# A change to a kernel

A Trainium2 kernel in raw Bass. Each change is traced through the code before it is run; then its result is given, and at the end why.

## The inputs

From the reference program:

~~~python
D_MODEL = 1024
BATCH = 1
SEQ = 512
DEPTH = 1
GLA_HEADS = 4
GLA_DK = D_MODEL // 8
GLA_DV = D_MODEL // 4
GLA_GATE_RANK = 16
GLA_TAU = 16.0
GLA_CHUNK = 64
GLA_K_WIDTH = GLA_HEADS * GLA_DK
GLA_V_WIDTH = GLA_HEADS * GLA_DV
ATT_GROUPS = ((128, 1), (512, 4), (2048, 16))
ATT_HEADS_PER_GROUP = 8
ATT_HEAD_DIM = 64
ATT_BLOCK = 128
ROT_DIM = ATT_HEAD_DIM // 4
ROPE_THETA = 500000.0
ATT_QKV_WIDTH = len(ATT_GROUPS) * ATT_HEADS_PER_GROUP * ATT_HEAD_DIM
ATT_OUT_WIDTH = ATT_HEADS_PER_GROUP * ATT_HEAD_DIM
IN_SPLIT_SIZES = (GLA_K_WIDTH, GLA_K_WIDTH, GLA_V_WIDTH, GLA_V_WIDTH, GLA_GATE_RANK,
                  ATT_QKV_WIDTH, ATT_QKV_WIDTH, ATT_QKV_WIDTH, D_MODEL, D_MODEL)
IN_WIDTH = sum(IN_SPLIT_SIZES)
N_EXPERTS = 32
TOP_K = 4
EXPERT_FF = D_MODEL
SWIGLU_LIMIT = 7.0
SWIGLU_ALPHA = 1.702
MOE_BLOCK = 128
EPS = 1e-5
kernel_name = 'hybrid_gla_dilated_attn_moe'
_drawn_inputs = setup_inputs
def setup_inputs(seed: int = 0) -> dict:
    key = jax.random.key(seed)
    ks = jax.random.split(key, 17)
    def nrm(k, shape, scale):
        return jax.random.normal(k, shape, jnp.float32) * scale
    return {
        'x': nrm(ks[0], (BATCH, SEQ, D_MODEL), 1.0),
        'norm_mix_g': 1.0 + nrm(ks[1], (DEPTH, D_MODEL), 0.02),
        'w_in': nrm(ks[2], (DEPTH, D_MODEL, IN_WIDTH), D_MODEL ** -0.5),
        'gla_gate_up': nrm(ks[3], (DEPTH, GLA_GATE_RANK, GLA_K_WIDTH), GLA_GATE_RANK ** -0.5),
        'gla_gate_bias': nrm(ks[4], (DEPTH, GLA_K_WIDTH), 0.1),
        'gla_norm_g': 1.0 + nrm(ks[5], (DEPTH, GLA_DV), 0.02),
        'w_branch_gla': nrm(ks[6], (DEPTH, GLA_V_WIDTH, D_MODEL), GLA_V_WIDTH ** -0.5),
        'w_branch_att': nrm(ks[7], (DEPTH, ATT_OUT_WIDTH, D_MODEL), ATT_OUT_WIDTH ** -0.5),
        'w_mix_out': nrm(ks[8], (DEPTH, D_MODEL, D_MODEL), D_MODEL ** -0.5),
        'norm_ffn_g': 1.0 + nrm(ks[9], (DEPTH, D_MODEL), 0.02),
        'router_w': nrm(ks[10], (DEPTH, D_MODEL, N_EXPERTS), D_MODEL ** -0.5),
        'router_b': nrm(ks[11], (DEPTH, N_EXPERTS), 0.01),
        'expert_w_gate_up': nrm(ks[12], (DEPTH, N_EXPERTS, D_MODEL, 2 * EXPERT_FF), D_MODEL ** -0.5),
        'expert_b_gate_up': nrm(ks[13], (DEPTH, N_EXPERTS, 2 * EXPERT_FF), 0.01),
        'expert_w_down': nrm(ks[14], (DEPTH, N_EXPERTS, EXPERT_FF, D_MODEL), EXPERT_FF ** -0.5),
        'expert_b_down': nrm(ks[15], (DEPTH, N_EXPERTS, D_MODEL), 0.01),
        'norm_final_g': 1.0 + nrm(ks[16], (D_MODEL,), 0.02),
    }
def setup_inputs(seed=0):
    import zlib
    import numpy as np
    out = dict(_drawn_inputs(seed))
    spreads = {}
    factors = {'expert_b_gate_up': 8.0, 'expert_b_down': 8.0, 'norm_final_g': 2.859}
    for name, (base, spread) in spreads.items():
        noise = np.random.default_rng([zlib.crc32(name.encode()), seed]).standard_normal(out[name].shape)
        drawn = base * np.exp(spread * noise) if base else spread * noise
        out[name] = jnp.asarray(drawn.astype(out[name].dtype))
    for name, factor in factors.items():
        out[name] = (out[name] * factor).astype(out[name].dtype)
    return out
~~~

## The kernel

This version passes the check below. Parts that the changes do not touch are left out, as marked.

~~~python
import math
from contextlib import ExitStack, contextmanager
import numpy as np
import concourse.bass as bass
from concourse import mybir
F32 = mybir.dt.float32
F32R = mybir.dt.float32r
I32 = mybir.dt.int32
U32 = mybir.dt.uint32
ALU = mybir.AluOpType
ACT = mybir.ActivationFunctionType
AX = mybir.AxisListType
# ... lines 13 to 38 left out
N_EXPERTS, TOP_K, FF = 32, 4, D_MODEL
# ... lines 40 to 97 left out
        self.before = self.at + self.n
# ... lines 99 to 102 left out
class Kernel:
# ... lines 104 to 120 left out
    def build(self):
        nc = self.nc
        with ExitStack() as top:
# ... lines 124 to 149 left out
            with ExitStack() as late:
# ... lines 151 to 155 left out
                with ExitStack() as moe:
# ... lines 157 to 159 left out
                    later = [self.sb(moe, f"expert_chunk_late{j}", [P, 2, self.WIDE]) for j in range(self.RING - self.GU)]
# ... lines 161 to 166 left out
                    self.chunk_loaded = [self.sem(f"expert_chunk_loaded{j}") for j in range(self.RING)]
                    first = [self.sb(moe, f"expert_chunk{j}", [P, 2, self.WIDE]) for j in range(self.GU)]
# ... lines 169 to 184 left out
                    self.moe = {n: self.sem("moe_" + n) for n in (
                        "tables_in", "weight_rows", "weights_turned", "used", "gu", "sig", "p", "act", "act_turned", "aT_out",
# ... lines 187 to 368 left out
        S = {n: self.sem("gla_" + n) for n in (
            "cleared", "kd_turned", "kd_out", "products", "masked", "updates", "state_done", "o_full", "y_squared",
            "y_means", "y_powed", "y_done", "y_turned", "y_out")}
# ... lines 372 to 838 left out
        S = {n: self.sem("att_" + n) for n in ("scores", "max_done", "exp_done", "inverted", "probs_done", "probs_turned",
                                               "probsT", "pv_done", "pair_out")}
# ... lines 841 to 1082 left out
    def mix_and_route(self, stack):
# ... lines 1084 to 1092 left out
        S = {n: self.sem("mix_" + n) for n in ("y_hi", "y_lo", "x_in", "att_gated", "added", "merged_hi", "merged_lo",
                                               "gates_ready")}
# ... lines 1095 to 1120 left out
        before = self.sb(stack, "before_r", [P, P], F32R)
# ... lines 1122 to 1135 left out
        with nc.Block() as block:
            @block.sync
            def _(sp):
# ... lines 1139 to 1163 left out
                for k in range(6):
                    self.load_gate_up(sp, k, 0, k)
# ... lines 1166 to 1170 left out
                for k in range(6, self.GU):
                    self.load_gate_up(sp, k, 0, k)
# ... lines 1173 to 1176 left out
                for b in range(NB):
                    if b == NB - 1:
                        sp.wait_ge(R["halfway"], 1)
                        for q in range(3):
                            self.load_gate_up(sp, self.body_chunk(0, q), 1, q)
# ... lines 1182 to 1186 left out
                for q in range(3, 6):
                    self.load_gate_up(sp, self.body_chunk(0, q), 1, q)
# ... lines 1189 to 1515 left out
    CHUNKS, PER_HALF, WIDE = 12, 4, 1024
    RING = 16
    GU, PER_BODY, BUFFERS = 8, 12, 4
# ... lines 1519 to 1521 left out
    def body_chunk(self, e, q):
        return self.GU + self.PER_BODY * e + q
    def load_gate_up(self, sp, c, e, k):
        src = self.t["expert_w_gate_up"][0][bass.ds(e, 1), k * P:(k + 1) * P, :]
        self.load_chunk(sp, c, src.rearrange("a p (k n) -> p (a k) n", k=2))
    def load_down(self, sp, c, e, q):
        src = self.t["expert_w_down"][0][bass.ds(e, 1), 2 * q * P:(2 * q + 2) * P, :]
        self.load_chunk(sp, c, src.rearrange("a (p k) n -> p (a k) n", p=P))
# ... lines 1530 to 1535 left out
    def load_chunk(self, sp, c, src):
        r = c % self.RING
        sp.dma_start(self.expert_ring[r][:], src).then_inc(self.chunk_loaded[r], 16)
    def chunk_here(self, pe, c):
        pe.wait_ge(self.chunk_loaded[c % self.RING], 16 * (c // self.RING + 1))
        return self.expert_ring[c % self.RING]
# ... lines 1542 to 1597 left out
    def experts(self, stack):
        nc, t = self.nc, self.t
        E, GU, BODY, RING = N_EXPERTS, self.GU, self.PER_BODY, self.RING
# ... lines 1601 to 1619 left out
        S = self.moe
# ... lines 1621 to 1656 left out
                                        self.ident[:])
                last.then_inc(S["act_turned"], 1)
        def rows_back(act, e, dst):
            for f in range(2):
                act.wait_ge(S["x_turned"], 2 * e + f + 1)
                act.copy(dst[:, HALF_KT * f:HALF_KT * (f + 1), :], turned(f)).then_inc(S["x_out"], 1)
        def act_back(act, e, dst):
            for j in range(G):
                act.wait_ge(S["act_turned"], G * e + j + 1)
                act.copy(dst[:, :, :, part_rows(j)].rearrange("p q k r -> p k q r"),
                         turned_act(j).rearrange("p (k q r) -> p k q r", k=2, q=PARTS)).then_inc(S["aT_out"], 1)
        def gate_up_bias(pe, e):
            pe.wait_ge(self.bias_in[e % 2], 16 * G * (e // 2 + 1))
            for j, bank in enumerate(h_banks):
                pe.matmul(bank, self.bias_place[part_rows(j), :], self.bias_rows[e % 2][part_rows(j), :].bitcast(F32R),
                          start=True, stop=False)
        def gate_up_chunk(pe, c, k, x=xT):
            w = chunk_here(pe, c)
            for j, bank in enumerate(h_banks):
                for p in range(PARTS):
                    last = pe.matmul(bank[part_rows(p), :], x[:, k, part_rows(j)], w[:, p // 2, p % 2 * COLS:(p % 2 + 1) * COLS],
                                     start=False, stop=(k == KT - 1))
            last.then_inc(S["used"], 1)
        def down_chunk(pe, c, q):
            w = chunk_here(pe, c)
            for kk in range(2):
                for j in range(G):
                    for p in range(PARTS):
                        last = pe.matmul(y_of(j)[part_rows(p), :], aT[:, q, kk, part_rows(j)], w[:, kk, p * PIECE:(p + 1) * PIECE],
                                         start=(q == 0 and kk == 0), stop=(q == 3 and kk == 1))
            last.then_inc(S["used"], 1)
        def last_down_chunk(pe, c, q):
            w = chunk_here(pe, c)
            for kk in range(2):
                for m, bank in enumerate(last_banks):
                    last = pe.matmul(bank[taken, :], as_act(xT)[:, q, kk, :], w[:, kk, m * COLS:(m + 1) * COLS],
                                     start=(q == 0 and kk == 0), stop=(q == 3 and kk == 1))
            last.then_inc(S["used"], 1)
        def body_pe(pe, e):
            more = e < E - 2
            for q in range(BODY):
                c = self.body_chunk(e, q)
                if q == 0:
                    pe.wait_ge(S["x_out"], 2 * e + 4)
                    if e == 0:
                        pe.wait_ge(S["gu"], 2)
                        gate_up_bias(pe, 1)
                if q < GU:
                    gate_up_chunk(pe, c, q)
                else:
                    if q == GU:
                        pe.wait_ge(S["aT_out"], G * e + G)
                        if e:
                            pe.wait_ge(S["y_out"], G * e)
                    if q == BODY - 2 and e == E - 2:
                        turn_act(pe, E - 1, range(2))
                    if q == BODY - 1 and e == E - 2:
                        turn_act(pe, E - 1, range(2, G))
                    down_chunk(pe, c, q - GU)
                if q == 2:
                    turn_act(pe, e, range(2))
                if q == 3:
                    turn_act(pe, e, range(2, G))
                if q == 9 and more:
                    turn_rows(pe, e + 2)
                    pe.wait_ge(S["gu"], 2 * e + 4)
                    gate_up_bias(pe, e + 2)
        def gate_sigmoid(act, e, first=False):
            act.wait_ge(S["gu"], 2 * e + 1)
            if not first:
                act.wait_ge(S["act"], e)
            act.activation(sg[:, 0:HELD], gv[:, 0:HELD], ACT.Sigmoid, scale=SWIGLU_ALPHA).then_inc(S["sig"], 1)
        def rows_out(act, e):
            act.wait_ge(S["used"], self.body_chunk(e, BODY - 1) + 1)
            act.wait_ge(S["pieces"], 2 * e + 2)
            if e:
                act.wait_ge(S["scattered"], 16 * G * e)
            for j in range(G):
                act.activation(y[:, j * PIECE:(j + 1) * PIECE], y_of(j), ACT.Copy,
                               scale=self.piece_weight[e % self.BUFFERS][:, j:j + 1]).then_inc(S["y_out"], 1)
# ... lines 1737 to 1742 stand in the diff
                act_back(act, E - 1, as_act(xT))
            rows_out(act, e)
        def swiglu(dve, e, c, first=False):
            dve.wait_ge(S["used"], c + 1)
            if not first:
                dve.wait_ge(S["act"], e)
            by_row = lambda v: v[:, 0:HELD].rearrange("t (j k p) -> t j k p", k=2, p=P)
            dve.tensor_scalar(by_row(gv), gates_ups[:, :, :, :, 0], SWIGLU_LIMIT, None, ALU.min).then_inc(S["gu"], 1)
            dve.tensor_scalar(by_row(uv), gates_ups[:, :, :, :, 1], SWIGLU_LIMIT, -SWIGLU_LIMIT, ALU.min,
                              ALU.max).then_inc(S["gu"], 1)
            dve.wait_ge(S["gu"], 2 * e + 2)
            dve.scalar_tensor_tensor(out=uv[:, 0:HELD], in0=uv[:, 0:HELD], scalar=1.0, in1=gv[:, 0:HELD], op0=ALU.add,
                                     op1=ALU.mult).then_inc(S["p"], 1)
            dve.wait_ge(S["p"], e + 1)
            dve.wait_ge(S["sig"], e + 1)
            if not first:
                dve.wait_ge(S["act_turned"], G * e)
            dve.tensor_tensor(a[:, 0:HELD], uv[:, 0:HELD], sg[:, 0:HELD], ALU.mult).then_inc(S["act"], 1)
        def body_dve(dve, e):
            more = e < E - 2
            if more:
                u = (e + 2) % self.BUFFERS
                if e > 1:
                    dve.wait_ge(S["scattered"], 16 * G * (e - 1))
                list_take(dve, e + 2, u)
                pieces_take(dve, e + 2, u)
            else:
                list_hot(dve, E - 1)
            swiglu(dve, e + 1, self.body_chunk(e, GU - 1))
        def further_experts(dve):
            link = self.link("dve", dve)
            link(dve.tensor_tensor(cmp[:], self.past[:].unsqueeze(1).to_broadcast([P, self.FURTHER, E]),
                                   starts[:].unsqueeze(2).to_broadcast([P, self.FURTHER, E]), ALU.is_le))
            link(dve.tensor_reduce(be[:], cmp[:], AX.X, ALU.add))
            link(dve.tensor_scalar(self.block_expert[:], be[:], float(E - 1), None, ALU.min))
        def bias_products(pe, b):
            for m in range(2):
                pe.matmul(sums[b][:, m, :], self.weightsT[:, b * P:(b + 1) * P], self.down_bias[:, m * COLS:(m + 1) * COLS],
                          start=True, stop=False)
        def hi_products(pe, b):
            for m in range(2):
                pe.wait_ge(S["y_hi"], m + 1)
                pe.matmul(sums[b][:, m, :], hotT[taken, b, :], y_hi[taken, m * COLS:(m + 1) * COLS], start=False, stop=False)
        def lo_products(pe, b):
            for m in range(2):
                pe.wait_ge(S["y_lo"], m + 1)
                last = pe.matmul(sums[b][:, m, :], hotT[taken, b, :], y_lo[taken, m * COLS:(m + 1) * COLS], start=False, stop=True)
            last.then_inc(S["totals"], 1)
        def add_total(dve, b):
            dve.wait_ge(total_in[b], 16)
            dve.wait_ge(S["totals"], b + 1)
            dve.tensor_tensor(self.total_sb[b], self.total_sb[b], sums[b].rearrange("p m n -> p (m n)"),
                              ALU.add).then_inc(S["summed"], 1)
        LAST = E - 1
        def over_bodies(engine, body):
            for e in range(LAST):
                body(engine, e)
        with nc.Block() as block:
            @block.sync
            def _(sp):
                self.load_gate_up(sp, self.body_chunk(0, 6), 1, 6)
                sp.wait_ge(self.normed_stored, 16 * NB)
                self.load_gate_up(sp, self.body_chunk(0, 7), 1, 7)
                sp.dma_start(starts[:], t["block_starts"]).then_inc(S["tables_in"], 16)
                sp.dma_start(quadrant[:], t["quadrant"]).then_inc(S["tables_in"], 16)
                sp.dma_start(self.h[:, 3, :], t["norm_final_g"].unsqueeze(0).partition_broadcast(P).rearrange("p a n -> p (a n)")
                             ).then_inc(S["tables_in"], 16)
# ... lines 1810 to 1829 stand in the diff
                    sp.dma_start(self.total_sb[b], self.total[b * P:(b + 1) * P, :]).then_inc(total_in[b], 16)
                for b in range(NB - 1):
                    sp.wait_ge(S["done"], b + 1)
                    sp.dma_start(t["out"][0, b * P:(b + 1) * P, :], fin[b]).then_inc(self.out_stored, 16)
                for m in range(2):
                    at = slice(m * COLS, (m + 1) * COLS)
                    sp.wait_ge(S["done"], NB + m)
                    sp.dma_start(t["out"][0, SEQ - P:SEQ, at], fin[NB - 1][:, at]).then_inc(self.out_stored, 16)
                further_sp(sp)
                sp.wait_ge(self.out_stored, 16 * (NB + 1))
            @block.gpsimd
            def _(pool):
                pool.memset(half[:], -0.5).then_inc(S["half_set"], 1)
                self.last_row = pool.to_reg(SEQ - 1)
                last = pool.to_reg((FIRST_SLOTS + 1) * E - 1)
                self.last_piece = pool.to_reg(SEQ * PARTS - 1)
                pool.wait_ge(S["table_cleared"], 16)
                pool.wait_ge(S["records"], 3)
                for j in range(TOP_K):
                    self.list_place(pool, 0, j, last)
                gather(pool, 1, 1)
                for b in range(1, NB):
                    for j in range(TOP_K):
                        self.list_place(pool, b, j, last)
                pool.wait_ge(S["placed"], 16 * NB * TOP_K)
                pool.dma_start(self.lists[:].rearrange("p e n -> p (e n)"),
                               self.table[E:, :].rearrange("(p e) n -> p (e n)", e=E)).then_inc(S["lists_in"], 16)
                for p in range(PARTS):
                    pool.dma_start(self.piece_lists[part_rows(p)].rearrange("p j e n -> p j (e n)"),
                                   self.table[E:(FIRST_SLOTS + 1) * E, :].rearrange("(j p e) n -> p j (e n)", j=G, e=E)
                                   ).then_inc(S["lists_in"], 16)
                def body(pool, e):
                    if e < E - 2:
                        gather(pool, e + 2, (e + 2) % self.BUFFERS)
                    scatter(pool, e, e % self.BUFFERS)
                over_bodies(pool, body)
                pool.wait_ge(S["half_set"], 1)
                for b in range(NB):
                    pool.wait_ge(S["means"], b + 1)
                    pool.tensor_tensor(rs[:, b:b + 1], ss[:, b:b + 1], half[:], ALU.pow).then_inc(S["powed"], 1)
                pool.wait_ge(S["scattered"], 16 * G * LAST)
                further_pool(pool)
            @block.scalar
            def _(act):
                rows_back(act, 0, as_rows(aT))
                act.wait_ge(S["weights_turned"], 1)
                act.copy(self.weightsT[:], self.bank[5][0:3 * E, :]).then_inc(S["weights_out"], 1)
                rows_back(act, 1, xT)
                gate_sigmoid(act, 0, first=True)
                over_bodies(act, body_act)
                act.wait_ge(S["used"], self.body_chunk(LAST, 3) + 1)
                act.wait_ge(S["last_weight"], 1)
                for m, bank in enumerate(last_banks):
                    act.activation(y_hi[taken, m * COLS:(m + 1) * COLS], bank[taken, :], ACT.Copy,
                                   scale=last_weight[taken, 0:1]).then_inc(S["y_hi"], 1)
                for b in range(NB):
                    act.wait_ge(S["summed"], b + 1)
                    if b >= 2:
                        act.wait_ge(S["squared"], b - 1)
                    act.activation(squares[b % 2][:], self.total_sb[b], ACT.Square,
                                   accum_out=ss[:, b:b + 1]).then_inc(S["squared"], 1)
                further_act(act)
            @block.vector
            def _(dve):
                list_hot(dve, 1)
                list_index(dve, 1)
                dve.wait_ge(S["tables_in"], 48)
                further_experts(dve)
                dve.wait_ge(self.normed_stored, 16 * NB)
                swiglu(dve, 0, GU - 1, first=True)
                dve.wait_ge(S["lists_in"], 16 * (1 + PARTS))
                dve.scalar_tensor_tensor(out=self.piece_rows[:].rearrange("p e j -> p j e"), in0=self.piece_lists[:, :, :, 0],
                                         scalar=float(PARTS), in1=quadrant[:].unsqueeze(2).to_broadcast([P, G, E]),
                                         op0=ALU.mult, op1=ALU.add).then_inc(S["all_pieces"], 1)
                dve.tensor_copy(last_weight[:], self.lists[:, LAST, 1:2]).then_inc(S["last_weight"], 1)
                pieces_take(dve, 0, 0)
                pieces_take(dve, 1, 1)
                over_bodies(dve, body_dve)
                dve.wait_ge(S["hot_turned"], 1)
                dve.tensor_copy(hotT[:], self.bank[2].rearrange("p (b n) -> p b n", n=P)).then_inc(S["hotT"], 1)
# ... lines 1910 to 1933 left out
            def _(pe):
# ... lines 1935 to 1941 left out
                for c in range(GU):
# ... lines 1943 to 1960 left out
                for q in range(4):
                    last_down_chunk(pe, self.body_chunk(LAST, q), q)
# ... lines 1963 to 1968 left out
                pe.wait_ge(S["y_out"], G * LAST)
# ... lines 1970 to 1981 left out
    def further_memory(self, stack):
        E, W, RING = N_EXPERTS, self.WIDE, 4
        F = self.further = {}
        F["ring"] = [self.sb(stack, f"further_chunk{j}", [P, 2, W]) for j in range(RING)]
# ... lines 1986 to 2004 left out
    def further_blocks(self):
        nc, t = self.nc, self.t
        E, N, W, RING = N_EXPERTS, self.CHUNKS, self.WIDE, 4
# ... lines 2008 to 2013 left out
        S = {n: self.sem("further_" + n) for n in (
            "in", "cleared", "place", "hot", "listed", "none", "index", "gathered", "x_turned", "xT", "picked", "used",
# ... lines 2016 to 2018 left out
        loaded = [self.sem(f"further_loaded{j}") for j in range(RING)]
# ... lines 2020 to 2033 left out
        def further_sp(sp):
# ... lines 2035 to 2042 left out
            def body(i):
                e = expert_of(sp, i)
                for j in range(N):
# ... lines 2046 to 2048 left out
                    sp.wait_ge(S["used"], N * i + j + 1)
                    sp.dma_start(ring[j % RING][:], src.rearrange("a (k p) n -> p (a k) n", p=P)).then_inc(loaded[j % RING], 16)
# ... lines 2051 to 2142 left out
        def further_pe(pe):
            pe.sem_inc(S["used"], RING)
# ... lines 2145 to 2150 left out
            def body(i):
# ... lines 2152 to 2163 left out
                for j in range(N):
# ... lines 2165 to 2175 left out
                    pe.wait_ge(loaded[j % RING], 16 * ((N // RING) * i + j // RING + 1))
                    x = aT if half == 2 else xT
                    for kk in range(2):
                        for m, bank in enumerate(banks):
                            last = pe.matmul(bank, x[:, 2 * k + kk, :], ring[j % RING][:, kk, m * COLS:(m + 1) * COLS],
                                             start=(half == 2 and k == 0 and kk == 0), stop=(k == self.PER_HALF - 1 and kk == 1))
                    last.then_inc(S["used"], 1)
                    if j == 2 * self.PER_HALF - 1:
                        pe.wait_ge(S["used"], N * i + j + 1 + RING)
                        pe.sem_inc(S["h_full"], 1)
                pe.wait_ge(S["used"], N * i + N + RING)
# ... lines 2187 to 2204 left out
~~~

## The check

Each version is built for the chip and then run in the instruction-level simulator with its race detector on. The run must end, and the outputs must be finite and agree with the reference within bounds. A version can fail by a data race, a semaphore race, a deadlock, NaN or inf, wrong values, a read of memory that it has not written, or a refusal by the build. The simulator fills memory that was never written with NaN and refuses most reads of bytes that still belong to an earlier tile.

## Change 1, to the kernel above

~~~diff
--- before.py
+++ after.py
@@ -1737,6 +1737,10 @@
         def body_act(act, e):
             act_back(act, e, aT)
             gate_sigmoid(act, e + 1)
+            for q in range(BODY - GU):
+                c = self.body_chunk(e + 1, GU + q if e + 1 < LAST else q)
+                act.wait_ge(S["used"], c - RING + 1)
+                self.load_down(act, c, e + 1, q)
             if e < E - 2:
                 rows_back(act, e + 2, xT)
             else:
@@ -1810,20 +1814,15 @@
                 def body(sp, e):
                     for q in range(BODY):
                         c = self.body_chunk(e, q)
-                        if c < RING:
-                            continue
-                        sp.wait_ge(S["used"], c - RING + 1)
-                        if q < GU:
-                            self.load_gate_up(sp, c, e + 1, q)
-                        else:
-                            self.load_down(sp, c, e, q - GU)
+                        if c >= RING and (q < GU or e == 0):
+                            sp.wait_ge(S["used"], c - RING + 1)
+                            if q < GU:
+                                self.load_gate_up(sp, c, e + 1, q)
+                            else:
+                                self.load_down(sp, c, e, q - GU)
                         if q == GU and e < E - 2:
                             self.load_bias_rows(sp, e + 2, e)
                 over_bodies(sp, body)
-                for q in range(4):
-                    c = self.body_chunk(LAST, q)
-                    sp.wait_ge(S["used"], c - RING + 1)
-                    self.load_down(sp, c, LAST, q)
                 for b in range(NB):
                     sp.wait_ge(S["used"], self.body_chunk(LAST - 1, b // 2) + 1)
                     sp.wait_ge(S["scattered"], 16 * G * LAST)
~~~

### Trace

1. Hunks in order.
   - `body_act(e)`: after `gate_sigmoid(act, e + 1)`, four loads of expert e+1's down chunks are added on the scalar queue, each behind `act.wait_ge(S["used"], c - RING + 1)`. They touch `expert_ring[c % 16]` and `chunk_loaded[c % 16]`.
   - `body(sp, e)`: down loads now run only for e == 0. For e ≥ 1, q ≥ 8, both the wait on `used` and the load are gone. `load_bias_rows(sp, e + 2, e)` stays.
   - The SP tail that loaded the four down chunks of expert 31 is removed.

2. Names and operands. `body_chunk(e, q)` is 8 + 12e + q, with GU = 8, BODY = 12, RING = 16. `BODY`, `GU` and `RING` are locals of `experts`. `LAST = E - 1` is assigned below `body_act` but before any call of it, so the closure finds 31. `load_down(act, c, e, q)` ends in `dma_start` on the given engine. The DMA page of the Trainium skill gives ACT the hardware descriptor path for plain copies, and the shape is the one SP used. Legal.

3. Is every chunk loaded exactly once? Chunks 0..7 and 8..15 come from the mix phase and the top of this SP block. SP body 0 loads 16..19 with expert 0's down weights. SP body 1 loads 20..27 (gate/up of expert 2). ACT at e = 0 takes c = 8+12+8+q = 28..31, down of expert 1. SP body 2 loads 32..39. Middle, e = 14: ACT takes 196..199 with expert 15, which PE body 15 reads at q = 8..11 as 188+8..11. The numbers match.

4. Last trips. ACT at e = 29 has e+1 = 30 < 31, so c = 8+360+8+q = 376..379, down of expert 30. ACT at e = 30 has e+1 = 31, so c = 380..383 with expert 31, q = 0..3. `last_down_chunk(pe, self.body_chunk(LAST, q), q)` reads 380..383. SP body 30 loads gate/up chunks 368..375. No gap and no duplicate.

5. Can ACT overwrite a slot still being read? Chunk 28 goes to slot 12, last held by chunk 12. The wait is `used` ≥ 13. `used` is incremented only by the PE's last matmul of each chunk, in chunk order, and the TensorE page says matmuls start and complete in program order. So 13 means chunk 12's reads are over. For e = 30, c = 380 waits for 365, after chunk 364, which is slot 12 (364 = 16·22+12). Closed.

6. Can SP and ACT, now both filling one slot, cross? Slot 12 gets 12 (SP), 28 (ACT), 44 (SP, gate/up in body 3), 60 (SP, body_chunk(4,4)), 76 (ACT, body_chunk(5,8)). SP's load of 44 waits for `used` ≥ 29, and PE reaches 29 only after `chunk_here` waited for `chunk_loaded[12]` ≥ 32, the full increment of chunk 28. The ACT load of 76 waits for 61, after PE saw chunk 60 at 64. The DMA page warns that two DMAs in flight on one semaphore can mix their partial increments. Here the next load of a slot is issued only after PE has seen the previous one complete, whichever engine issues, so no two are in flight together. The semaphore has one possible meaning at each wait.

7. Does the placement in ACT's stream form a cycle? `gate_sigmoid(act, e+1)` waits for `gu` ≥ 2e+3, which DVE raises in `swiglu(e+1)` after `used` ≥ body_chunk(e,7)+1 = 16+12e. The new waits need 13+12e to 16+12e, so all four are met on arrival. At e = 30 they need 365..368 while 376 is already reached. The new waits never block ACT beyond the old flow.

8. Can PE need those chunks before ACT can get there? PE in body e+1 wants chunk 28+12e at q = 8. Before that, at q = 0 of body e+1, it waits for `x_out` ≥ 2e+6, which comes from `rows_back(act, e+2)`, later in the same `body_act(e)` than the new loads. So the loads are already issued. For the final expert, ACT reaches `act_back(E-1)` after issuing them. That one needs `act_turned`, which PE gives at q = 10 and 11 of body 30. Those bodies need chunks 376..379, issued in `body_act(29)`. No circle.

9. Does gate/up supply on SP depend on ACT in a circle? SP body e at q = 0 waits for `used` ≥ 12e−7, that is chunk 12e−8 = body_chunk(e−2, 8), a down chunk loaded by `body_act(e−3)` (by SP when e = 2). That body is upstream of body e. For e = 3: chunk 44 waits for 28's use, and 28 was issued in `body_act(0)`, whose sigmoid needs only chunks 8..15. Ordered.

10. The wait removed ahead of `load_bias_rows`. Before, it stood behind `used` ≥ 12e+1 (c = 16+12e). For e ≥ 1 the preceding wait is now q = 7's: c = 15+12e, `used` ≥ 12e. It overwrites `bias_rows[e % 2]`, read by `gate_up_bias(pe, e)` after q = 9 in body e−2, before chunk 12e−6. A count of 12e means chunk 12e−1 is finished, later than that. For e = 1, `gate_up_bias(pe, 1)` precedes chunk 8's matmuls and SP has waited for 12. For e = 0 the branch still waits for 1, as before. The body of `load_bias_rows` is left out, yet the printed wait suffices.

11. Waits lost with the removed tail. It supplied `used` ≥ 368 before the totals' loads. Those have their own `used` ≥ body_chunk(30, b//2)+1 = 369 or 370, and `scattered` ≥ 16·G·31. If `total_sb` overlays ring slots 0 and 1 (its definition is left out), chunks 368 and 369 were their last tenants, and the ACT loads of 380..383 go to slots 12..15. No collision in the printed lines. Later overlays of slots 12..15 would need chunk 383 consumed. Printed later work such as `y_hi` follows `used` ≥ 384.

12. Weighing. The riskiest new access is ACT's write of a ring slot shared with SP, closed by `act.wait_ge(S["used"], c - RING + 1)` together with PE's `chunk_here` wait. The dropped wait before the bias load is covered by the q = 7 wait. No new allocation or new arithmetic appears, and the same weights reach the same slots. The forecast is a pass, with small doubt left for unprinted overlays.

Verdict before the run: it passes the check (chance of passing: 93 in 100).

### Result

The version passed the check. It also gave the right result on a Trainium2 chip.

## Why change 1 passed

A near version deadlocked:

~~~text
DeadlockException: Deadlock detected!
simulate(): machine quiescent with 42 timeline(s) still parked — deadlock:
  core 0 I-5270: parked on SemWait { wait: SyncWait { sync_type: semaphore, id: 143, ant_name: Some("moe_used"), wait_mode: sem_ge_imm, wait_value: Some(29), wait_reg: None }, receive_overhead_ns: 0 }
  core 0 I-6048: parked on SemWait { wait: SyncWait { sync_type: semaphore, id: 150, ant_name: Some("moe_y_out"), wait_mode: sem_ge_imm, wait_value: Some(6), wait_reg: None }, receive_overhead_ns: 8 }
[cut]
~~~

From that version to this one:

~~~diff
--- before.py
+++ after.py
@@ -1738,4 +1738,8 @@
             act_back(act, e, aT)
             gate_sigmoid(act, e + 1)
+            for q in range(BODY - GU):
+                c = self.body_chunk(e + 1, GU + q if e + 1 < LAST else q)
+                act.wait_ge(S["used"], c - RING + 1)
+                self.load_down(act, c, e + 1, q)
             if e < E - 2:
                 rows_back(act, e + 2, xT)
~~~

The weak place is the supply of down chunks. SP now loads them only when `e == 0` (chunks 16..19), so every later one must come from `self.load_down(act, c, e + 1, q)`: 28..31 at e = 0 up to 380..383 at e = 30, each number once. The near version lacks that loop. There PE at chunk 28 waits for `chunk_loaded[12]` to reach 32, but chunk 12 alone gave 16. `used` stops at 28. The message shows a wait for `moe_used` 29, likely SP's before chunk 44 (44 - 16 + 1). The parked `moe_y_out` 6 likely waits for rows of expert 1, whose `rows_out` needs `used` 32.

The loop's place also matters. It stands after `gate_sigmoid(act, e + 1)`, whose `gu` implies `used` of 16 + 12e, which is the largest value the loop asks for up to e = 29 and more than the 368 it asks for at e = 30. It stands before `rows_back(act, e + 2, xT)`, whose `x_out` PE needs to start body e + 1. Reuse of a slot is held by `act.wait_ge(S["used"], c - RING + 1)`. PE's `chunk_here` wait lies behind each such count, so two loads of one slot are never in flight on one semaphore.

The rule, that each chunk PE waits for needs a load somebody issues, comes from the code. The DMA skill page allows plain copies from ACT and warns about loads sharing a semaphore. The chip result was also right.

The trace in hindsight. The forecast was right. Steps 3 and 4 decided it by counting every down chunk on ACT, including the switch to `q` for expert 31. Steps 7 and 8 closed the cycle question, and step 6 the shared semaphore. Step 10 leans on the left-out body of `load_bias_rows`, and step 11 on the left-out placement of `total_sb`. The simulator run with its race detector reported nothing on either, which settles them for the simulator; the chip run shows only a right result.

To carry over. When ring loads move from one queue to another, list every chunk number with the engine that now loads it, the last expert included. Then check that the new queue reaches each load before any wait that depends on its use, and that no two loads of one slot are in flight on its semaphore.
